# A change to a kernel

A Trainium2 kernel in raw Bass. Each change is traced through the code before it is run; then its result is given, and at the end why.

## The inputs

From the reference program:

~~~python
D_MODEL = 1024
BATCH = 1
SEQ = 256
DEPTH = 2
N_A_LAYERS = DEPTH // 2
N_B_LAYERS = DEPTH - N_A_LAYERS
PLE_DIM = 256
SSM_DIM = D_MODEL
SSM_GROUP_DIM = 16
SSM_GROUPS = SSM_DIM // SSM_GROUP_DIM
SSM_STATE = 64
SSM_CHUNK = 128
N_HEADS = 8
HEAD_DIM = 64
Q_BLOCK = 128
REL_BUCKETS = 32
REL_MAX_EXACT = REL_BUCKETS // 2
REL_MAX_DIST = 128
D_FF = 2816
CONV_WIDTH = 3
NEG_INF = -1e30
EPS = 1e-6
A_HEADS = 8
A_KV_HEADS = 2
A_WIDTH = A_HEADS * HEAD_DIM
A_KV_WIDTH = A_KV_HEADS * HEAD_DIM
IDX_HEADS = 4
IDX_DIM = 64
IDX_SCALE = (IDX_HEADS * IDX_DIM) ** -0.5
TOPK_MAX = 256
POOL_WINDOWS = (2, 4, 8, 16)
POOL_GROUP = 128
POOL_WIDTH = POOL_GROUP * len(POOL_WINDOWS)
EVEN_MIX_WIDTH = A_WIDTH + POOL_WIDTH
EVEN_IN_COLS = A_WIDTH + 2 * A_KV_WIDTH + IDX_HEADS * IDX_DIM + IDX_DIM + IDX_HEADS + POOL_WIDTH
C_HEADS = 16
C_WIDTH = C_HEADS * HEAD_DIM
D_FF_2 = -(-8 * D_MODEL // (3 * 256)) * 256
N_EVEN = (DEPTH + 1) // 2
N_ODD = DEPTH // 2
def setup_inputs(seed=0):
    out = dict(first_inputs(seed))
    for name, value in second_inputs(seed + 1).items():
        if name != "x":
            out[name + "_2"] = value
    return out
def setup_inputs(seed=0):
    import zlib
    import numpy as np
    out = dict(_drawn_inputs(seed))
    spreads = {}
    factors = {'ssm_norm': 3.835,
     'ssm_lambda_re': 8.0,
     'lambda_q1': 3.418,
     'lambda_k1': 4.62,
     'lambda_q2': 2.94,
     'lambda_k2': 4.326,
     'ple_norm': 3.691,
     'ev_q_norm_g_2': 8.0,
     'ev_k_norm_g_2': 8.0}
    for name, (base, spread) in spreads.items():
        noise = np.random.default_rng([zlib.crc32(name.encode()), seed]).standard_normal(out[name].shape)
        drawn = base * np.exp(spread * noise) if base else spread * noise
        out[name] = __import__('jax').numpy.asarray(drawn.astype(out[name].dtype))
    for name, factor in factors.items():
        out[name] = (out[name] * factor).astype(out[name].dtype)
    return out
~~~

## The kernel

This version passes the check below. Parts that the changes do not touch are left out, as marked.

~~~python
import math
from contextlib import ExitStack
import numpy as np
import concourse.bass as bass
from concourse import mybir
P = 128
D = 1024
T = 256
KT = D // P
TT = T // P
FF = 2816
STEPS = FF // (2 * P)
# ... lines 13 to 23 left out
RING = 6
SPLIT = 3
# ... lines 26 to 28 left out
START, BANK, N_SLOTS, _u = {}, {}, 0, 0
for _name, _n in STAGES:
    START[_name], BANK[_name] = N_SLOTS, _u
# ... lines 32 to 48 left out
class Count:
    def __init__(self, sem):
        self.sem, self.n, self.i, self.per = sem, 0, None, 0
    def value(self):
        return self.n if self.i is None else self.i * self.per + self.n
# ... lines 54 to 58 left out
class Counts:
    def __init__(self, eng, sems):
        self.eng, self.sems, self.c = eng, sems, {}
    def of(self, name):
        if name not in self.c:
            self.c[name] = Count(self.sems(name))
        return self.c[name]
    def up(self, ins, name):
        c = self.of(name)
        c.n += 1
        ins.then_inc(c.sem, 1)
    def up_and_wait(self, ins, name):
        self.up(ins, name)
        self.eng.wait_ge(self.of(name).sem, self.of(name).value())
# ... lines 73 to 76 left out
    def wait(self, name, k=1):
        c = self.of(name)
        c.n += k
        self.eng.wait_ge(c.sem, c.value())
# ... lines 81 to 87 left out
def program(nc, a, out):
# ... lines 89 to 91 left out
    with ctx:
        def sb(name, shape, dt=f32):
            return ctx.enter_context(nc.sbuf_tensor(name, shape, dt))
        ring = sb("ring", [P, RING, 2048])
        w_hi = sb("w_hi", [P, SPLIT, 2048], f32r)
        w_lo = sb("w_lo", [P, SPLIT, 2048], f32r)
        x = sb("x", [P, KT, T])
        sq = sb("sq", [P, KT, T])
        par = sb("par", [P, N_COLS])
        rstd = sb("rstd", [P, T])
        tok = sb("tok", [P, 4])
# ... lines 103 to 109 left out
        acc = ctx.enter_context(nc.psum_tensor("acc", [P, 4, 512], f32))
        up = [ctx.enter_context(nc.psum_tensor(f"up{i}", [P, 2, T], f32)) for i in range(2)]
        aux = [ctx.enter_context(nc.psum_tensor(f"aux{i}", [P, 512], f32)) for i in range(2)]
        eps, neg_lam, sub_g, lam_e = little[:, 0:1], little[:, 1:2], little[:, 2:3], little[:, 3:5]
        def pcol(name, lo=0, n=None):
            s, e = COLS[name]
            return par[:, s + lo:(s + lo + n) if n else e]
        ident, ones = pcol("ident"), pcol("ones")
        def gain(name, m):
            return pcol("gain", GAIN[name] * KT + m, 1)
        sems = {}
        def sem(name):
            if name not in sems:
                sems[name] = ctx.enter_context(nc.semaphore(name))
            return sems[name]
        ring_full = [sem(f"ring_full{i}") for i in range(RING)]
        DMAS = ["par", "x", "s5_par", "s5_mat", "s5_c", "s5_t", "pe0", "pe1", "bias_oh", "bias_w",
                "bias_r", "causal", "stickmask", "outd"]
        dma = {n: sem(f"dma_{n}") for n in DMAS}
# ... lines 129 to 141 left out
        (s_cs, s_sn, s_p, s_c, s_b, s_y, s_tmat, s_prep, s_mag, s_phi, s_e, s_t, s_init) = carve(
            (PAIRS, P), (PAIRS, P), (2, 2, 2 * T), (2, PAIRS, 32), (2, KT, P), (2, T), (P,), (3, PAIRS), (PAIRS,),
            (PAIRS,), (3, PAIRS), (2, 2, 2), (2, 2))
# ... lines 145 to 151 left out
        (d_k, d_q, d_v, d_bias, d_tmp, d_sq, d_l, d_a, d_at, d_st) = carve(
            (KT, T), (KT, T), (TT, D), (HEADS, T), (3, 2 * T), (2, 2 * T), (2, 2 * T), (2, T),
            (2, 2 * T), (64,))
        d_oh = mix[0:33, 0:384 + HEADS]
        (e_v, e_k, e_q, e_pl, e_tmp, e_sq, e_l, e_a, e_at, e_mask, e_causal, e_w, e_rel, e_st, e_m8,
         e_out, e_pa, e_cnt, e_pw) = carve(
            (TT, P), (T,), (4, T), (7, T), (3, 2 * T), (2, 2 * T), (2, 2 * T), (2, 2 * T), (4, 2 * T),
            (2, T), (2, T), (TT, 4), (T,), (64,), (8,), (2, T), (4, 16 + T), (4, T), (4, P))
# ... lines 160 to 165 stand in the diff
            return v.rearrange("p e (c t) -> p e c t", c=2)
        def local(table, n, k):
            return table[:, 2 * n:2 * n + 2].unsqueeze(2).broadcast_to([P, 2, k, P])
        def hi(name):
            return opnd[SET[name]][:, 0]
        def lo(name):
            return opnd[SET[name]][:, 1]
        block = ctx.enter_context(nc.Block())
        @block.sync
        def _(sp):
            def load(r, slot):
                sp.dma_start(ring[:, r], a["stream"][slot].rearrange("a p n -> (a p) n")).then_inc(ring_full[r], 16)
            sp.dma_start(par[:], a["par"]).then_inc(dma["par"], 16)
            sp.dma_start(x[:], a["x"]).then_inc(dma["x"], 16)
# ... lines 180 to 182 left out
            with sp.Fori(0, turns) as i:
                for r in range(RING):
                    sp.wait_ge(sem("w_ready"), i * RING + (r + 1))
                    load(r, bass.ds(i * RING + (RING + r), 1))
            for s in range(RING * (turns + 1), N_SLOTS):
                sp.wait_ge(sem("w_ready"), s - RING + 1)
                load(s % RING, slice(s, s + 1))
            c = Counts(sp, sem)
            for m in range(KT):
                c.wait("x_ready", 8 * 9 + 1 if m == 0 else 1)
                sp.dma_start(out[m], x[:, m]).then_inc(dma["outd"], 16)
            sp.wait_ge(dma["outd"], 16 * KT)
        @block.gpsimd
        def _(pool):
            c = Counts(pool, sem)
            def low_part(s, k=0):
                c.wait("w_hi_ready")
# ... lines 200 to 206 stand in the diff
                c.wait("s5_prod", 2)
                c.up(nc.gpsimd.tensor_tensor(m[:, :, 1], r[:, :, 0], m[:, :, 1], ALU.subtract), "s5_sum")
                c.up(nc.gpsimd.tensor_tensor(m[:, :, 0], m[:, :, 0], r[:, :, 1], ALU.add), "s5_sum")
# ... lines 210 to 214 left out
                c.up(nc.gpsimd.tensor_tensor(by_chunk(s_p[:, 0]), local(s_cs, n, 4), by_chunk(z), ALU.mult),
                     "s5_out_pool")
# ... lines 217 to 226 stand in the diff
                c.enter(i, w_hi_ready=RING, w_ready=RING)
                for k in range(RING):
                    low_part(first, k)
                c.leave(turns)
            for s in range(first + turns * RING, N_SLOTS):
                low_part(s)
        @block.scalar
        def _(act):
# ... lines 235 to 237 left out
            def high_part(s, i=None):
                dyn = 0 if i is None else i
                act.wait_ge(ring_full[s % RING], dyn * 16 + 16 * (s // RING + 1))
                if s >= SPLIT:
                    act.wait_ge(sem("mm_done"), dyn * RING + (s - SPLIT + 1))
                c.up(A(w_hi[:, s % SPLIT], ring[:, s % RING], ACT.Copy), "w_hi_ready")
            def high_parts_to(s):
                while ahead[0] <= min(s, N_SLOTS - 1):
                    high_part(ahead[0])
                    ahead[0] += 1
            def new_operand(name, squares=True):
                for m in range(KT):
                    if squares:
                        c.up(A(sq[:, m], x[:, m], ACT.Square), "sq_ready")
                    c.up(A(hi(name)[:, m], x[:, m], ACT.Copy, scale=gain(name, m)), "hi_ready")
            def from_psum(name, m, src, buf, scale=1.0):
                b = buf[:, m % 2]
                if m >= 2:
# ... lines 256 to 266 stand in the diff
            w = s_work
            c.up(A(w[:, 0], s_prep[:, 2], ACT.Exp), "dt")
            c.wait("s5_mu")
# ... lines 270 to 288 stand in the diff
                c.up_and_wait(A(s_cs[:, q], s_sn[:, q], ACT.Sin, scale=TWO_PI / 2), "s5_sin")
# ... lines 290 to 303 stand in the diff
            def operand_tile(name, m):
                c.wait("x_ready")
                c.up(A(sq[:, m], x[:, m], ACT.Square), "sq_ready")
                c.up(A(hi(name)[:, m], x[:, m], ACT.Copy, scale=gain(name, m)), "hi_ready")
            for m in range(KT):
                s = START["glu"] + m
                high_parts_to(s + 2)
                act.wait_ge(sem("mm_done"), s + 1)
# ... lines 312 to 344 left out
            def pe_operand(l):
                act.wait_ge(dma[f"pe{l}"], 16)
# ... lines 347 to 381 left out
            def attn_copy(n, at, per):
# ... lines 383 to 385 left out
                for j in range(per):
                    t = (n // 2) % 2
                    dst = at[:, per * t + j].rearrange("p (k q) -> p k q", k=2)[:, 0:nk, (n % 2) * P:(n % 2) * P + P]
                    c.up(A(dst, src[:, j, 0:nk], ACT.Copy), "at_sb")
            act.dma_start(f_pe[:, 0:2], a["p0"]).then_inc(dma["pe0"], 16)
# ... lines 391 to 393 left out
            S = START["kvq"]
            high_parts_to(S + 2)
            c.wait("mix_free")
# ... lines 397 to 403 stand in the diff
                high_parts_to(S + 4 + n + 2)
                norm_stats(n, d_tmp, d_sq, d_st, None, 8)
            high_parts_to(S + 14)
# ... lines 407 to 422 left out
            for m in range(KT):
                c.wait("o_norm")
                c.up(A(hi("diff")[:, m], sq[:, m], ACT.Copy, scale=sub_g), "hi_ready")
            residual("ffn1", START["wo"])
            act.dma_start(f_pe[:, 0:2], a["p1"]).then_inc(dma["pe1"], 16)
# ... lines 428 to 430 left out
            S = START["evin"]
            high_parts_to(S + 2)
            c.wait("mix_free")
# ... lines 434 to 440 stand in the diff
            high_parts_to(S + 9)
            for m in range(4):
                c.wait("pool_ps")
                from_psum("mixed", m, aux[m % 2][:, 0:T], e_out, pcol("pscale", m, 1))
            for n in range(8 + 2):
# ... lines 446 to 449 left out
                if n >= 5 and n % 2:
                    c.wait("pv")
                    h = (n - 5) // 2
                    from_psum("mixed", 4 + h, aux[h % 2][:, 0:T], e_out)
            c.wait("pv")
            from_psum("mixed", 7, aux[1][:, 0:T], e_out)
            residual("ffn2", START["evout"])
            ffn(2, "odd")
            S = START["qkv"]
            high_parts_to(S + 2)
# ... lines 460 to 466 stand in the diff
            nc.scalar.preload_act_table_set("natural_log_exp_and_others")
            for n in range(STICKS + 5):
                if n < STICKS:
                    c.wait("z_sb")
                    t = k_t[:, n % 2]
                    c.up_and_wait(A(t, k_z[:, n % 4], ACT.Abs), "act_step")
                    c.up_and_wait(A(t, t, ACT.Exp, scale=-1.0), "act_step")
                    c.up(A(t, t, ACT.Ln, bias=1.0), "log1p")
                if 3 <= n < STICKS + 3:
# ... lines 476 to 479 left out
                    c.up(A(k_a[:, h % 2], k_z[:, h % 4], ACT.Exp), "a_sb")
                if n >= 6 and n % 2 == 0:
                    m = n // 2 - 3
                    act.wait_ge(sem("stick_pv"), 2 * m + 2)
                    from_psum("stick", m, aux[m % 2][:, 0:T], k_out)
            residual("ffn3", START["out"])
            ffn(3, None)
        @block.vector
        def _(dve):
            c = Counts(dve, sem)
# ... lines 490 to 506 stand in the diff
            c.up(V.memset(eps, EPS), "eps")
            w = s_work
            lr, li = s_prep[:, 0], s_prep[:, 1]
            def less_whole_turns(dst, src, tmp):
                step(V.tensor_scalar(tmp, src, ROUND, -ROUND, ALU.add, ALU.add))
                step(V.tensor_tensor(dst, src, tmp, ALU.subtract))
            dve.wait_ge(dma["s5_par"], 16)
            c.wait("dt")
            c.up_and_wait(V.tensor_tensor(w[:, 1], lr, w[:, 0], ALU.mult), "s5_mu")
# ... lines 516 to 521 left out
            dve.wait_ge(dma["par"], 16)
            step(V.tensor_tensor(tok[:, 0:2], pcol("lam")[:, 0:2], pcol("lam")[:, 2:4], ALU.mult))
            c.up(V.tensor_scalar(sub_g, pcol("subln"), 1.0 - LAM_INIT, None, ALU.mult), "lam_prod")
            def s5_turns(g):
                q = slice(8 * g, 8 * g + 8)
                step(V.tensor_tensor(s_cs[:, q], s_tmat.unsqueeze(1).broadcast_to([P, 8, P]),
                                     s_phi[:, q].unsqueeze(2).broadcast_to([P, 8, P]), ALU.mult))
                less_whole_turns(s_sn[:, q], s_cs[:, q], s_sn[:, q])
                c.tell("s5_frac")
            def s5_cosines(g):
                q = slice(8 * g, 8 * g + 8)
                c.wait("s5_half")
                step(V.tensor_scalar(s_cs[:, q], s_cs[:, q], -2.0, 1.0, ALU.mult, ALU.add))
                c.tell("s5_tables")
            dve.wait_ge(dma["s5_t"], 16)
# ... lines 537 to 549 stand in the diff
                if s == 2:
                    c.wait("mag")
                    c.wait("s5_sc", 4)
                    step(V.tensor_tensor(w[:, 6], w[:, 5], w[:, 5], ALU.mult))
                    step(V.tensor_scalar(w[:, 6], w[:, 6], -2.0, 1.0, ALU.mult, ALU.add))
                    step(V.tensor_tensor(w[:, 6], w[:, 6], s_mag, ALU.mult))
                    step(V.tensor_scalar(w[:, 6], w[:, 6], -1.0, None, ALU.add))
# ... lines 557 to 572 left out
                    dve.wait_ge(dma["s5_c"], 16)
                    cr, ci, t0, t1 = (s_raw[:, k] for k in range(4))
                    fr = w[:, 9].unsqueeze(2).broadcast_to([P, PAIRS, 32])
                    fi = w[:, 10].unsqueeze(2).broadcast_to([P, PAIRS, 32])
                    step(V.tensor_tensor(t0, cr, fr, ALU.mult))
                    step(V.tensor_tensor(t1, ci, fi, ALU.mult))
                    step(V.tensor_tensor(s_c[:, 0], t0, t1, ALU.subtract))
                    step(V.tensor_tensor(t0, cr, fi, ALU.mult))
                    step(V.tensor_tensor(t1, ci, fr, ALU.mult))
# ... lines 582 to 588 stand in the diff
                if n:
                    c.wait("s5_sum", 2)
                if n >= 3:
                    c.wait("s5_out_pool")
                bu = acc[:, 2 * (n % 2):2 * (n % 2) + 2].rearrange("p e (k t) -> p e k t", t=P)
                c.up(V.tensor_tensor(by_chunk(s_m[:, n % 3]), local(s_cs, n, 4), bu, ALU.mult), "s5_prod")
                c.up(V.tensor_tensor(by_chunk(s_m[:, 3]), local(s_sn, n, 4), bu, ALU.mult), "s5_prod")
            def s5_scans(n):
                z = s_m[:, n % 3]
                def scans(chunk):
# ... lines 599 to 605 left out
                    dve.wait_ge(sem("s5_scanned"), c.of("s5_scanned").value())
# ... lines 607 to 624 left out
            def s5_output(m):
                dve.wait_ge(sem("s5_y"), 2 * m + 2)
                c.up_and_wait(V.scalar_tensor_tensor(s_y[:, 0], sq[:, m], pcol("dskip", m, 1), aux[m % 2][:, 0:T],
                                                     ALU.mult, ALU.add), "s5_ysum")
            def s5_low(m):
                c.wait("hi_ready")
                c.up(V.tensor_tensor(lo("s5")[:, m], s_y[:, 1], hi("s5")[:, m].bitcast(f32), ALU.subtract), "lo_ready")
# ... lines 632 to 646 left out
            for m in range(KT):
                c.wait("gated")
                step(V.tensor_tensor(f_h[:, 0], up[m % 2][:, 0], f_gg[:, 0], ALU.mult))
                c.tell("up_free")
                c.up_and_wait(V.tensor_tensor(x[:, m], x[:, m], f_h[:, 0], ALU.add), "x_ready")
                if m:
                    low_tile("ffn0", m - 1)
            low_tile("ffn0", KT - 1)
            def ffn(l, end):
                S = START[f"ffn{l}"]
                conv = l < 2
# ... lines 658 to 664 stand in the diff
                    us = f_u[:, 0:2, 2:258]
                    if conv:
                        over_rms(us, u)
                        for t in range(2):
# ... lines 669 to 677 left out
                            ins = V.scalar_tensor_tensor(f_c[:, t], f_u[:, t, 0:256], w4[0], f_c[:, t], ALU.mult, ALU.add)
                            if t == 0:
                                c.up_and_wait(ins, "g_ready")
# ... lines 681 to 691 left out
                    c.up_and_wait(V.tensor_tensor(hl, f_h[:, 0], hh.bitcast(f32), ALU.subtract), "h_ready")
# ... lines 693 to 704 left out
                for m in range(KT):
                    if m % 2 == 0:
                        c.wait("acc_bank") if m < KT - 2 else dve.wait_ge(sem("mm_done"), S + 33)
                    c.up_and_wait(V.tensor_tensor(x[:, m], x[:, m], acc[:, m // 2, (m % 2) * T:(m % 2) * T + T],
                                                  ALU.add), "x_ready")
                    if m and end:
                        low_tile(end, m - 1)
                if end:
                    low_tile(end, KT - 1)
            def pe_operand():
                for k in range(2):
                    c.wait("pe_hi")
                    c.up(V.tensor_tensor(opnd[1][:, 1, 6 + k], f_pe[:, k], opnd[1][:, 0, 6 + k].bitcast(f32),
                                         ALU.subtract), "pe_ready")
# ... lines 719 to 725 stand in the diff
                    dve.wait_ge(sem("mm_done"), S + (0 if g == 0 else g + 1) + 1)
                    over_rms(f_u[:, b:b + 2, 2:258], (u0 + g) % 2)
                    c.tell("ple_u")
                    if g == 0:
                        dve.wait_ge(sem("mm_done"), S + 2)
                    c.wait("gated")
                    step(V.tensor_tensor(f_c[:, b:b + 2], f_c[:, b:b + 2],
                                         acc[:, g].rearrange("p (a t) -> p a t", a=2), ALU.mult))
                    for e in range(2):
                        m = 2 * g + e
                        c.up_and_wait(V.tensor_tensor(x[:, m], x[:, m], f_c[:, b + e], ALU.add), "x_ready")
                        if m:
                            low_tile(ends[0], m - 1)
                low_tile(ends[0], KT - 1)
# ... lines 740 to 746 stand in the diff
                    for e in range(2):
                        m = 2 * g + e
                        c.up_and_wait(V.tensor_tensor(x[:, m], x[:, m], up[(u0 + g) % 2][:, e], ALU.add), "x_ready")
                        if m:
                            low_tile(name, m - 1)
                    c.tell("up_free")
                low_tile(name, KT - 1)
            def values(s, u, dst, n):
                dve.wait_ge(sem("mm_done"), s + 1)
                for t in range(TT):
                    step(V.tensor_scalar(dst[:, t], up[u][:, t, 0:n], tok[:, 2 + t:3 + t], None, ALU.mult))
            def head_norm(n, count, S, u0, tmp, st, last):
                if n < count:
                    dve.wait_ge(sem("mm_done"), S + n + 1)
# ... lines 761 to 769 left out
            def softmax_head(n, lbuf, st, bias):
# ... lines 771 to 775 left out
                c.up_and_wait(V.scalar_tensor_tensor(L, S2, HD ** -0.5, bias.unsqueeze(1).broadcast_to([P, 2, nk]),
                                                     ALU.mult, ALU.add), "scores_read")
                c.up(V.tensor_reduce(st[:, 40 + 2 * b:42 + 2 * b], L, AX.X, ALU.max, negate=True), "neg_max")
            def softmax_tail(n, lbuf, abuf, st, diff):
# ... lines 780 to 787 left out
                if diff:
                    step(V.tensor_tensor(r[:, 1:2], r[:, 1:2], neg_lam, ALU.mult))
                    step(V.tensor_scalar(L[:, 1], L[:, 1], r[:, 1:2], None, ALU.mult))
                    c.up(V.scalar_tensor_tensor(abuf[:, b, 0:nk], L[:, 0], r[:, 0:1], L[:, 1], ALU.mult, ALU.add),
# ... lines 792 to 796 left out
                dve.wait_ge(sem("probs"), c.of("probs").value())
            pe_operand()
            ffn(0, "ple0")
            ple(0, ["kv", "q"])
# ... lines 801 to 807 stand in the diff
            c.wait("rstd")
            def diff_normed(n):
                dst = (d_k if n % 2 == 0 else d_q)[:, 2 * (n // 2):2 * (n // 2) + 2]
                c.up_and_wait(V.scalar_tensor_tensor(dst, d_tmp[:, n % 3].rearrange("p (a t) -> p a t", a=2),
                                                     pcol("qk", n % 2, 1),
                                                     acc[:, n % 2].rearrange("p (a t) -> p a t", a=2),
# ... lines 814 to 816 left out
            dve.wait_ge(dma["bias_r"], 16)
            for n in range(2 * HEADS + 1):
                if n < 2 * HEADS:
                    h = n // 2
                    bias = d_bias[:, h, 0:T] if n % 2 else d_bias[:, h, P:T]
# ... lines 822 to 827 left out
            for m in range(KT):
                if m % 2 == 0:
                    c.wait("o_bc")
                c.up_and_wait(V.tensor_tensor(sq[:, m], sq[:, m], acc[:, m // 2, (m % 2) * T:(m % 2) * T + T],
                                              ALU.mult), "o_norm")
                c.wait("hi_ready")
                c.up(V.scalar_tensor_tensor(lo("diff")[:, m], sq[:, m], sub_g, hi("diff")[:, m].bitcast(f32),
                                            ALU.mult, ALU.subtract), "lo_ready")
            residual("ffn1", START["wo"], BANK["wo"])
            pe_operand()
# ... lines 838 to 844 stand in the diff
                step(V.tensor_scalar(e_w[:, t], up[u0 % 2][:, t, P:P + 4], tok[:, 2 + t:3 + t], 1.0 / 16,
                                     ALU.mult, ALU.mult))
            c.tell("up_free")
            c.wait("rstd")
            def even_normed(n):
                src = e_tmp[:, n % 3].rearrange("p (a t) -> p a t", a=2)
                bc = acc[:, n % 2].rearrange("p (a t) -> p a t", a=2)
                if n == 0:
                    step(V.tensor_copy(e_pl[:, 0], src[:, 1]))
                    c.up_and_wait(V.scalar_tensor_tensor(e_k, src[:, 0], pcol("evqk", 0, 1), bc[:, 0],
                                                         ALU.mult, ALU.mult), "qk_ready")
                else:
                    c.up_and_wait(V.scalar_tensor_tensor(e_q[:, 2 * n - 2:2 * n], src, pcol("evqk", 1, 1), bc,
# ... lines 858 to 860 left out
            for n in range(3):
                dve.wait_ge(sem("mm_done"), S + 5 + n)
# ... lines 863 to 873 left out
            dve.wait_ge(dma["causal"], 48)
            for g in range(4):
                step(V.tensor_tensor(e_cnt[:, g], e_cnt[:, g], (e_pa if g % 2 else e_pb)[:, g, 16:], ALU.mult))
            c.up_and_wait(V.tensor_tensor(e_cnt, e_cnt, e_pl[:, 3:7], ALU.subtract), "pooled")
# ... lines 878 to 902 left out
            low_of("mixed", 7, e_out)
            residual("ffn2", START["evout"], BANK["evout"])
# ... lines 905 to 911 stand in the diff
            c.wait("rstd")
            for n in range(8):
                dve.wait_ge(sem("mm_done"), S + 5 + n)
# ... lines 915 to 917 left out
            dve.wait_ge(dma["stickmask"], 32)
# ... lines 919 to 943 left out
        def _(pe):
            c = Counts(pe, sem)
            MM = nc.tensor.matmul
            used = [0]
            def slot_ready(s, i=None):
                pe.wait_ge(sem("w_ready"), s + 1 if i is None else i * 6 + (s + 1))
            def bank(i=None, loop_uses=0):
                u = used[0]
                used[0] += 1
                if u >= 2:
                    pe.wait_ge(sem("up_free"), u - 1 if i is None else i * 4 + (u - 1))
                return up[u % 2]
            def three(o, l_hi, l_lo, r_hi, r_lo, start, stop):
                MM(o, l_hi, r_hi, start=start, stop=False, skip_group_check=True)
                MM(o, l_lo, r_hi, start=False, stop=False, skip_group_check=True)
                return MM(o, l_hi, r_lo, start=False, stop=stop, skip_group_check=True)
            def up_slot(name, s, i=None, fresh=False, tiles=2):
# ... lines 961 to 963 left out
                for k in range(KT):
                    if fresh:
                        c.wait("hi_ready")
# ... lines 967 to 972 left out
            def token_slot(name, s, fresh=False):
# ... lines 974 to 976 left out
                for k in range(KT):
                    if fresh:
                        c.wait("hi_ready")
# ... lines 980 to 985 left out
                c.up(ins, "mm_done")
            def down_slot(s, ops, first, last, i=None, each=False):
                slot_ready(s, i)
                b = s % SPLIT
                for m in range(KT):
                    for k in range(2):
                        w = slice((8 * k + m) * P, (8 * k + m + 1) * P)
                        ins = three(acc[:, m // 2, (m % 2) * T:(m % 2) * T + T], w_hi[:, b, w], w_lo[:, b, w],
                                    opnd[1][:, 0, ops + k], opnd[1][:, 1, ops + k],
                                    first and k == 0 and m % 2 == 0, last and k == 1)
# ... lines 996 to 1014 stand in the diff
            S = START["w_in"]
# ... lines 1016 to 1036 stand in the diff
                c.wait("s5_out_pool")
                if n % 2 == 0 and m >= 2:
                    c.wait("s5_ysum")
                for part, order in ((0, (0, 1)), (1, (1, 0))):
                    for e in range(2):
                        q = 2 * b + e
                        for k in range(2):
                            ins = MM(aux[m % 2][32 * q:32 * q + 32, 0:T], s_c[:, order[k], 2 * n + e],
# ... lines 1045 to 1052 left out
            for n in range(2 * KT + 1):
                if n + 2 < 2 * KT:
                    s5_in(n + 2)
                if n == 0:
                    c.wait("s5_tables", 4)
                if n:
                    s5_out(n - 1)
            S = START["glu"]
            for m in range(KT):
                up_slot("s5", S + m, fresh=(m == 0))
            def ffn(l, name):
                S = START[f"ffn{l}"]
                assert used[0] == BANK[f"ffn{l}"]
# ... lines 1066 to 1072 stand in the diff
                    c.wait("h_ready", 2)
                    ins = down_slot(s, 2 * parity, first, last, i, each)
                    c.up(ins, "mm_done")
# ... lines 1076 to 1079 left out
                with pe.Fori(0, 4) as i:
                    c.enter(i, h_ready=4, mm_done=6)
# ... lines 1082 to 1088 left out
            def ple(l):
                S = START[f"ple{l}"]
                assert used[0] == BANK[f"ple{l}"]
                up_slot(f"ple{l}", S, fresh=True)
                rms()
# ... lines 1094 to 1100 stand in the diff
                c.wait("hn_sq")
                for e in range(2):
                    for t in range(TT):
                        col = 16 * (n % 2) + 4 * t + 2 * e
                        ins = MM(aux[0][:, col:col + 2], sqb[:, n % 2, e * T + t * P:e * T + (t + 1) * P],
# ... lines 1106 to 1117 left out
            def transposes(n, abuf, per):
# ... lines 1119 to 1122 left out
                for j in range(per):
                    for k in range(nk):
                        o = 4 // per * j + k
                        ins = nc.tensor.transpose(up[n % 2][:, o // 2, (o % 2) * P:(o % 2 + 1) * P],
                                                  abuf[:, n % 2, j * T + k * P:j * T + (k + 1) * P], ident)
                c.up(ins, "at_ps")
            def head_values(h, o, v, at, rows):
                MM(o[:, 0:T], v[:, 0], at[:, 0:T], start=True, stop=False, skip_group_check=True)
                return MM(o[:, P:T], v[:, 1], at[:, T + P:2 * T], start=False, stop=True, skip_group_check=True)
            ffn(0, "ffn0")
            ple(0)
            S = START["kvq"]
            assert used[0] == BANK["kvq"]
            token_slot("kv", S, fresh=True)
# ... lines 1137 to 1145 stand in the diff
            c.wait("lo_ready", 8)
            for n in range(8 + 2):
                if n < 8:
# ... lines 1149 to 1187 left out
            for m in range(KT):
                for t in range(TT):
                    ins = MM(acc[:, m // 2, (m % 2) * T + t * P:(m % 2) * T + (t + 1) * P],
                             d_st[:, 16 + 2 * m + t:17 + 2 * m + t].broadcast_to([P, P]), ident,
# ... lines 1192 to 1194 left out
            S = START["wo"]
            assert used[0] == BANK["wo"]
            for g in range(4):
                up_slot("diff", S + g, fresh=(g == 0))
            ffn(1, "ffn1")
            ple(1)
# ... lines 1201 to 1209 stand in the diff
                    if n == 4:
                        c.wait("qk_ready")
                    head_bc(n - 2, e_st)
# ... lines 1213 to 1216 left out
            for qb in range(2):
# ... lines 1218 to 1225 left out
                if qb == 0:
                    c.wait("pooled")
                    for g in range(4):
                        if g >= 2:
                            c.wait("hi_ready")
# ... lines 1231 to 1242 left out
            for n in range(8 + 3):
# ... lines 1244 to 1247 left out
                if n >= 4 and n % 2 == 0:
                    h = n // 2 - 2
                    pe.wait_ge(sem("at_sb"), at0 + 4 * (h + 1))
                    c.wait("hi_ready")
                    for e in range(2):
# ... lines 1253 to 1256 left out
                        ins = MM(o[:, P:T], e_v[:, 1, HD * e:HD * e + HD], at[:, T + P:2 * T], start=False, stop=True,
                                 tile_position=(0, HD * e), skip_group_check=True)
                    c.up(ins, "pv")
            S = START["evout"]
            assert used[0] == BANK["evout"]
            c.wait("hi_ready", 2)
            c.wait("lo_ready", 8)
            for g in range(4):
                up_slot("mixed", S + g)
            ffn(2, "ffn2")
# ... lines 1267 to 1275 stand in the diff
                up_slot("odd", S + 4 + n)
            pe.wait_ge(dma["stickmask"], 32)
            c.wait("stick_qk", 8)
            for n in range(STICKS + 4):
                if n < STICKS:
                    m, r = n // 2, slice(HD * (n % 2), HD * (n % 2) + HD)
                    if n >= 2:
                        c.wait("z_sb")
                    MM(acc[:, n % 2, 0:T], k_k[r, m, 0:P], k_q[r, m, 0:T], start=True, stop=True)
                    c.up(MM(acc[:, n % 2, T:T + P], k_k[r, m, P:T], k_q[r, m, P:T], start=True, stop=True), "z_ps")
# ... lines 1286 to 1295 left out
                if n >= 4:
# ... lines 1297 to 1299 left out
                    if h % 2 == 0 and m >= 2:
                        c.wait("hi_ready")
# ... lines 1302 to 1309 left out
            c.wait("hi_ready", 2)
# ... lines 1311 to 1330 left out
def _stream(i):
    s = [_up(c) for c in _pieces(i["ssm_w_in"][0])]
    glu = i["ssm_w_glu"][0]
# ... lines 1334 to 1432 left out
~~~

## The check

Each version is built for the chip and then run in the instruction-level simulator with its race detector on. The run must end, and the outputs must be finite and agree with the reference within bounds. A version can fail by a data race, a semaphore race, a deadlock, NaN or inf, wrong values, a read of memory that it has not written, or a refusal by the build. The simulator fills memory that was never written with NaN and refuses most reads of bytes that still belong to an earlier tile.

## Change 1, to the kernel above

~~~diff
--- before.py
+++ after.py
@@ -160,6 +160,7 @@
         e_pb = mix[:, 3328:3328 + 4 * (16 + T)].rearrange("p (a b) -> p a b", a=4)
         (k_k, k_q, k_v, k_mask, k_tri, k_z, k_t, k_b, k_a, k_out) = carve(
             (KT, T), (KT, T), (TT, D), (384,), (P,), (4, 384), (2, 384), (2, 384), (2, 384), (2, T))
+        b_hi, b_lo = (v[:, START["w_in"] + 2].rearrange("p (r m c) -> p r m c", r=2, m=KT) for v in (w_hi, w_lo))
         def by_chunk(v):
             return v.rearrange("p e k (c t) -> p e (k c) t", c=2)
         def chunks(v):
@@ -200,7 +201,9 @@
                 r, b = (s + k) % RING, (s + k) % SPLIT
                 c.up(nc.gpsimd.tensor_tensor(w_lo[:, b], ring[:, r], w_hi[:, b].bitcast(f32), ALU.subtract),
                      "w_ready")
-            for s in range(START["glu"]):
+            c.wait("w_hi_ready")
+            c.wait("w_ready")
+            for s in range(1, START["glu"]):
                 low_part(s)
             def sums(n):
                 m, r = s_m[:, n % 3], s_m[:, 3]
@@ -217,10 +220,12 @@
             for n in range(2 * KT + 1):
                 if n < 2 * KT:
                     sums(n)
-                if n in (5, 8, 11):
-                    low_part(START["glu"] + n // 3 - 1)
+                if n == KT:
+                    low_part(START["glu"])
                 if n:
                     products(n - 1)
+            for s in range(START["glu"] + 1, START["glu"] + SPLIT):
+                low_part(s)
             first = START["glu"] + SPLIT
             turns = (N_SLOTS - first) // RING
             with pool.Fori(0, turns) as i:
@@ -256,11 +261,14 @@
                     act.wait_ge(sem("lo_ready"), KT * UNIT[name] + m - 1)
                 c.up_and_wait(A(b, src, ACT.Copy, scale=scale), "act_step")
                 c.up(A(hi(name)[:, m], b, ACT.Copy), "hi_ready")
-            def rms():
+            def rms(tokens=False):
+                nc.scalar.preload_act_table_set("natural_log_exp_and_others")
                 c.wait("ssq")
-                c.up(A(tok[:, 0:2], aux[0][:, 0:2], ACT.Sqrt, scale=1.0 / D, bias=eps), "rms")
-                c.wait("rstd_bc")
-                c.up(A(rstd[:], aux[1][:, 0:T], ACT.Copy), "rstd")
+                c.up_and_wait(A(rstd[:], aux[1][:, 0:T], ACT.Ln, scale=1.0 / D, bias=eps), "act_step")
+                c.up(A(rstd[:], rstd[:], ACT.Exp, scale=-0.5), "rstd")
+                if tokens:
+                    c.up_and_wait(A(tok[:, 2:4], aux[0][:, 0:2], ACT.Ln, scale=1.0 / D, bias=eps), "act_step")
+                    c.up(A(tok[:, 2:4], tok[:, 2:4], ACT.Exp, scale=-0.5), "rstd_tok")
             act.dma_start(s_prep, a["s5_par"]).then_inc(dma["s5_par"], 16)
             act.dma_start(s_tmat, a["tmat"]).then_inc(dma["s5_t"], 16)
             act.wait_ge(dma["s5_par"], 16)
@@ -270,19 +278,21 @@
             c.up(A(s_mag, w[:, 1], ACT.Exp), "mag")
             act.wait_ge(dma["par"], 16)
             act.wait_ge(dma["x"], 16)
-            new_operand("ssm")
-            high_parts_to(0)
+            for m in range(KT):
+                c.up(A(hi("ssm")[:, m], x[:, m], ACT.Copy, scale=gain("ssm", m)), "hi_ready")
+            high_parts_to(1)
+            for m in range(KT):
+                c.up(A(sq[:, m], x[:, m], ACT.Square), "sq_ready")
             act.dma_start(s_raw[:, 0:2, :, :], a["s5_c"]).then_inc(dma["s5_c"], 16)
             act.dma_start(s_b, a["s5_b"]).then_inc(dma["s5_mat"], 16)
-            high_parts_to(1)
             c.wait("lam_sum")
             c.up(A(lam_e, aux[1][:, 0:2], ACT.Exp), "lam_exp")
+            high_parts_to(2)
             c.wait("s5_turn")
             c.up(A(w[:, 4], s_phi, ACT.Sin, scale=TWO_PI), "s5_sc")
             c.up(A(w[:, 5], s_phi, ACT.Sin, scale=TWO_PI / 2), "s5_sc")
             c.up(A(s_e[:, 2], w[:, 12], ACT.Sin, scale=TWO_PI), "s5_sc")
             c.up(A(w[:, 13], w[:, 12], ACT.Sin, scale=TWO_PI / 2), "s5_sc")
-            high_parts_to(2)
             def s5_tables(g):
                 q = slice(8 * g, 8 * g + 8)
                 c.wait("s5_frac")
@@ -290,14 +300,23 @@
                 c.up(A(s_sn[:, q], s_sn[:, q], ACT.Sin, scale=TWO_PI), "s5_sin")
                 c.up(A(s_cs[:, q], s_cs[:, q], ACT.Square), "s5_half")
             s5_tables(0)
-            s5_tables(1)
             c.wait("eps")
             rms()
             high_parts_to(3)
-            s5_tables(2)
-            s5_tables(3)
-            high_parts_to(START["glu"] + SPLIT - 1)
+            for g in range(1, 4):
+                s5_tables(g)
+            act.wait_ge(dma["s5_mat"], 16)
+            act.wait_ge(sem("mm_done"), 3)
+            c.up(A(b_hi, s_b, ACT.Copy), "b_hi")
+            c.wait("s5_c_ready")
             for m in range(KT):
+                act.wait_ge(sem("up_free"), m // 2 + 1)
+                c.up(A(hi("s5")[:, m], sq[:, m], ACT.Copy), "u_hi")
+            high_parts_to(START["glu"])
+            for m in range(KT):
+                if m == KT - 1:
+                    act.wait_ge(sem("s5_bu"), 2 * KT)
+                    high_parts_to(START["glu"] + SPLIT - 1)
                 c.wait("s5_ysum")
                 c.up_and_wait(A(s_y[:, 1], s_y[:, 0], ACT.Gelu_apprx_tanh), "act_step")
                 c.up(A(hi("s5")[:, m], s_y[:, 1], ACT.Copy), "hi_ready")
@@ -397,7 +416,7 @@
             act.dma_start(d_oh, a["bias_oh"]).then_inc(dma["bias_oh"], 16)
             c.wait("bias_sb")
             act.dma_start(a["scratch"], d_sq[0:HEADS, 0, 0:384].unsqueeze(1).broadcast_to([HEADS, P, 384])).then_inc(dma["bias_w"], 16)
-            rms()
+            rms(True)
             act.wait_ge(dma["bias_w"], 16)
             act.dma_start(d_bias, a["scratch_toeplitz"]).then_inc(dma["bias_r"], 16)
             for n in range(8 + 1):
@@ -434,7 +453,7 @@
             act.dma_start(e_causal, a["causal"]).then_inc(dma["causal"], 16)
             act.dma_start(e_cnt, a["count"]).then_inc(dma["causal"], 16)
             act.dma_start(e_pw, a["pool_w"]).then_inc(dma["causal"], 16)
-            rms()
+            rms(True)
             for n in range(3 + 1):
                 high_parts_to(S + 1 + n + 2)
                 norm_stats(n, e_tmp, e_sq, e_st, None, 3)
@@ -460,7 +479,7 @@
             c.wait("mix_free")
             act.dma_start(k_mask, a["stickmask"]).then_inc(dma["stickmask"], 16)
             act.dma_start(k_tri, a["tri"]).then_inc(dma["stickmask"], 16)
-            rms()
+            rms(True)
             for s in range(S, S + 12):
                 high_parts_to(s + 2)
             high_parts_to(S + 14)
@@ -490,17 +509,22 @@
             V = nc.vector
             def step(ins):
                 c.up_and_wait(ins, "dve_step")
-            def low_tile(name, m):
+            def low_tile(name, m, squares=True):
                 c.wait("hi_ready")
                 c.up(V.scalar_tensor_tensor(lo(name)[:, m], x[:, m], gain(name, m), hi(name)[:, m].bitcast(f32),
                                             ALU.mult, ALU.subtract), "lo_ready")
+                if squares:
+                    add_square(m)
             def low_of(name, m, buf):
                 c.wait("hi_ready")
                 c.up(V.tensor_tensor(lo(name)[:, m], buf[:, m % 2], hi(name)[:, m].bitcast(f32), ALU.subtract),
                      "lo_ready")
-            def rms():
-                c.wait("rms")
-                c.up_and_wait(V.reciprocal(tok[:, 2:4], tok[:, 0:2]), "rstd_tok")
+            def add_square(m):
+                c.wait("sq_ready")
+                if m > 1:
+                    dve.wait_ge(sem("sq_sum"), c.of("sq_sum").value())
+                if m:
+                    c.up(V.tensor_tensor(sq[:, 0], sq[:, 0], sq[:, m], ALU.add), "sq_sum")
             def over_rms(dst, u):
                 c.up_and_wait(V.tensor_tensor(dst, up[u][:], rstd[:].unsqueeze(1).broadcast_to([P, 2, T]), ALU.mult),
                               "up_free")
@@ -537,13 +561,16 @@
             s5_turns(0)
             dve.wait_ge(dma["x"], 16)
             for m in range(KT):
-                low_tile("ssm", m)
+                low_tile("ssm", m, squares=False)
+            c.wait("w_hi_ready")
+            c.up(V.tensor_tensor(w_lo[:, 0], ring[:, 0], w_hi[:, 0].bitcast(f32), ALU.subtract), "w_ready")
+            for m in range(KT):
+                add_square(m)
             s5_turns(1)
             c.wait("lam_exp")
             step(V.tensor_tensor(neg_lam, little[:, 4:5], little[:, 3:4], ALU.subtract))
             step(V.tensor_scalar(neg_lam, neg_lam, -LAM_INIT, None, ALU.add))
             s5_turns(2)
-            rms()
             s5_turns(3)
             c.wait("rstd")
             for s in range(4):
@@ -582,7 +609,12 @@
                     c.up_and_wait(V.tensor_tensor(s_c[:, 1], t0, t1, ALU.add), "s5_c_ready")
                 dve.wait_ge(sem("mm_done"), START["w_in"] + s + 1)
                 over_rms(sq[:, 2 * s:2 * s + 2], s % 2)
+            c.wait("b_hi")
+            c.up(V.tensor_tensor(b_lo, s_b, b_hi.bitcast(f32), ALU.subtract), "b_lo")
             for g in range(4):
+                c.wait("u_hi", 2)
+                q = slice(2 * g, 2 * g + 2)
+                c.up(V.tensor_tensor(lo("s5")[:, q], sq[:, q], hi("s5")[:, q].bitcast(f32), ALU.subtract), "u_lo")
                 s5_cosines(g)
             def s5_products(n):
                 c.wait("s5_bu")
@@ -658,7 +690,6 @@
                 if conv:
                     for t in range(2):
                         step(V.memset(f_u[:, t, 0:2], 0.0))
-                rms()
                 c.wait("rstd")
                 def tile(s, k, u, i, n, parity, part):
                     dve.wait_ge(sem("mm_done"), s + k + 1 if i is None else i * 6 + (s + k + 1))
@@ -719,7 +750,6 @@
             def ple(l, ends):
                 S = START[f"ple{l}"]
                 u0 = BANK[f"ple{l}"]
-                rms()
                 c.wait("rstd")
                 for g in range(4):
                     b = 2 * (g % 2)
@@ -740,7 +770,7 @@
                 c.tell("mix_free")
                 for name in ends[1:]:
                     for m in range(KT):
-                        low_tile(name, m)
+                        low_tile(name, m, squares=False)
             def residual(name, S, u0):
                 for g in range(4):
                     dve.wait_ge(sem("mm_done"), S + g + 1)
@@ -801,7 +831,7 @@
             S, u0 = START["kvq"], BANK["kvq"]
             c.wait("bias_ps")
             c.up(V.tensor_copy(d_sq[0:HEADS, 0, 0:384], aux[0][0:HEADS, 0:384]), "bias_sb")
-            rms()
+            c.wait("rstd_tok")
             for g in range(4):
                 values(S + g, (u0 + g) % 2, d_v[:, :, g * 256:(g + 1) * 256], 256)
                 c.tell("up_free")
@@ -838,7 +868,7 @@
             ffn(1, "ple1")
             ple(1, ["even"])
             S, u0 = START["evin"], BANK["evin"]
-            rms()
+            c.wait("rstd_tok")
             dve.wait_ge(sem("mm_done"), S + 1)
             for t in range(TT):
                 step(V.tensor_scalar(e_v[:, t], up[u0 % 2][:, t, 0:P], tok[:, 2 + t:3 + t], None, ALU.mult))
@@ -905,7 +935,7 @@
             ffn(2, "odd")
             c.tell("mix_free")
             S, u0 = START["qkv"], BANK["qkv"]
-            rms()
+            c.wait("rstd_tok")
             for g in range(4):
                 values(S + g, (u0 + g) % 2, k_v[:, :, g * 256:(g + 1) * 256], 256)
                 c.tell("up_free")
@@ -996,19 +1026,13 @@
                     if each and m % 2 and m < KT - 1:
                         c.up(ins, "acc_bank")
                 return ins
-            def rms():
-                c.wait("sq_ready", 8)
-                for t in range(TT):
-                    for k in range(KT):
-                        ins = MM(aux[0][:, t:t + 1], sq[:, k, t * P:(t + 1) * P], ones[:, 0:1],
-                                 start=(k == 0), stop=(k == KT - 1))
+            def rms(tokens=False):
+                c.wait("sq_sum", KT - 1)
+                ins = MM(aux[1][:, 0:T], ones, sq[:, 0], start=True, stop=True)
+                if tokens:
+                    for t in range(TT):
+                        ins = MM(aux[0][:, t:t + 1], sq[:, 0, t * P:(t + 1) * P], ones[:, 0:1], start=True, stop=True)
                 c.up(ins, "ssq")
-            def rms_out():
-                c.wait("rstd_tok")
-                for t in range(TT):
-                    ins = MM(aux[1][:, t * P:(t + 1) * P], tok[:, 2 + t:3 + t].broadcast_to([P, P]), ident,
-                             start=True, stop=True)
-                c.up(ins, "rstd_bc")
             pe.wait_ge(dma["par"], 16)
             c.wait("lam_prod")
             c.up(MM(aux[1][:, 0:2], ones, tok[:, 0:2], start=True, stop=True), "lam_sum")
@@ -1016,21 +1040,20 @@
             up_slot("ssm", S, fresh=True)
             rms()
             up_slot("ssm", S + 1)
-            rms_out()
             up_slot("ssm", S + 2)
             up_slot("ssm", S + 3)
-            pe.wait_ge(dma["s5_mat"], 16)
-            c.wait("s5_c_ready")
+            c.wait("b_lo")
             def s5_in(n):
                 m, b = n // 2, n % 2
-                if n % 2 == 0:
-                    pe.wait_ge(sem("up_free"), m // 2 + 1)
+                if n % 4 == 0:
+                    c.wait("u_lo")
                 if n >= 2:
                     c.wait("s5_prod", 2)
                 for e in range(2):
                     r = slice(32 * (2 * b + e), 32 * (2 * b + e) + 32)
                     for k in range(2):
-                        ins = MM(acc[:, 2 * b + e, k * T:(k + 1) * T], s_b[r, k, m], sq[r, m], start=True, stop=True)
+                        ins = three(acc[:, 2 * b + e, k * T:(k + 1) * T], b_hi[r, k, m], b_lo[r, k, m],
+                                    hi("s5")[r, m], lo("s5")[r, m], True, True)
                 c.up(ins, "s5_bu")
             def s5_out(n):
                 m, b = n // 2, n % 2
@@ -1066,7 +1089,6 @@
                 up_slot(name, S, fresh=True)
                 rms()
                 up_slot(name, S + 1)
-                rms_out()
                 up_slot(name, S + 2)
                 up_slot(name, S + 3)
                 def down(s, parity, first=False, last=False, i=None, each=False):
@@ -1094,7 +1116,6 @@
                 c.wait("pe_ready", 2)
                 ins = down_slot(S + 1, 6, True, True)
                 c.up(ins, "mm_done")
-                rms_out()
                 for g in range(1, 4):
                     up_slot(f"ple{l}", S + g + 1)
             def head_stats(n, sqb):
@@ -1137,9 +1158,8 @@
             pe.wait_ge(dma["bias_oh"], 16)
             c.up(MM(aux[0][0:HEADS, 0:384], d_oh[:, 384:384 + HEADS], d_oh[:, 0:384], start=True, stop=True), "bias_ps")
             c.wait("bias_sb")
-            rms()
+            rms(True)
             token_slot("kv", S + 1)
-            rms_out()
             token_slot("kv", S + 2)
             token_slot("kv", S + 3)
             c.wait("hi_ready", 8)
@@ -1201,9 +1221,8 @@
             S = START["evin"]
             assert used[0] == BANK["evin"]
             token_slot("even", S, fresh=True)
-            rms()
+            rms(True)
             up_slot("even", S + 1)
-            rms_out()
             for n in range(1, 6):
                 up_slot("even", S + 1 + n)
                 if 2 <= n <= 4:
@@ -1267,9 +1286,8 @@
             S = START["qkv"]
             assert used[0] == BANK["qkv"]
             token_slot("odd", S, fresh=True)
-            rms()
+            rms(True)
             token_slot("odd", S + 1)
-            rms_out()
             token_slot("odd", S + 2)
             token_slot("odd", S + 3)
             for n in range(8):
~~~

### Trace

1. The hunks in order.
- Views `b_hi`/`b_lo` over slot 2 of `w_hi`/`w_lo`.
- Pool skips the low part of slot 0, waits once on `w_hi_ready` and `w_ready`, and runs slot 4 at n == 8 and slots 5 and 6 after the loop.
- ACT `rms` becomes Ln then Exp from `aux[1]`, plus `aux[0]` into `tok[:, 2:4]` for tokens.
- ACT prologue: the eight scaled copies, then `high_parts_to(1)`, then the squares; `lam_exp` stays after them; new `b_hi` and `u_hi`.
- DVE: `add_square` sums into `sq[:, 0]`, low part of slot 0, `b_lo`, `u_lo`; its `rms` is gone.
- PE: one ones-matmul into `aux[1][:, 0:T]`, `rms_out` is gone, and `s5_in` uses `three`.

2. View shape: r=2, m=8 and 2048 elements give c=128. `s_b` is carved as (2, KT, P), so the shapes match. `START["w_in"]` is defined in left-out lines, but `range(START["glu"])` for the four `w_in` slots and the `s + 1` waits fit 0 and 4. The index is 2, inside SPLIT = 3.

3. Can `b_hi` overwrite weights still in use? ACT does `act.wait_ge(sem("mm_done"), 3)`, so slots 0, 1 and 2 have been consumed. Pool's low part of slot 2 preceded that matmul through `w_ready`. The next user of buffer 2 is slot 5. ACT takes it after `act.wait_ge(sem("s5_bu"), 2 * KT)`, so all 16 `s5_in` groups are complete. Slot 4 uses buffer 1 and slot 6 buffer 0. `b_lo` on DVE follows `c.wait("b_hi")`, and pool's low part of slot 5 follows ACT's slot 5. These reuses are ordered.

4. Does the wait for 16 `s5_bu` deadlock? PE issues `s5_in(15)` in trip n=13, before `s5_out(12)`. ACT reaches m=7 after `s5_ysum` number 7, which needs `s5_y` at 14, that is `s5_out(13)`. `s5_in(15)` comes earlier on PE. Pool's slot 4 at n=8 needs `w_hi_ready` 5, which ACT gives before its m loop. Slots 5 and 6 are needed only in `glu`. No cycle shows.

5. Semaphore `w_ready` now has two writers. DVE makes the first increment; pool does `c.wait("w_ready")` to reach 1 before adding its own. Value 1 therefore means slot 0 and value 2 means slot 1. Pool's `w_hi_ready` count also moves by one for slot 0. SP reloads ring 0 only at `w_ready` 1, after DVE's read. DVE's read of `ring[:, 0]` is covered by ACT's `ring_full` wait through `w_hi_ready`.

6. Squares: ACT raises `sq_ready` eight times. At m=1 DVE adds `sq[:, 1]` to `sq[:, 0]`; for m=2 to 7 it first waits for the previous `sq_sum`. Seven increments per round match `c.wait("sq_sum", KT - 1)`. The Trainium skill says a same-engine read after write needs a semaphore; that wait supplies it. The column sum over 128 partitions by `ones` gives the full sum in every partition, and exp(-0.5 ln(v)) is 1/sqrt(v). The `eps` wait remains in front of ACT's first `rms`.

7. Removed waits: PE lost `dma["s5_mat"]` and `s5_c_ready`. It now waits for `b_lo`, which DVE raises after `s5_c_ready` and after `b_hi`, itself behind ACT's DMA wait. `up_free` moved to ACT before `u_hi`, and `u_lo` follows two `u_hi`. `s5_in(n)` waits for one `u_lo` at n = 0, 4, 8 and 12, each covering two tiles. The `s_c` and operand reads are ordered.

8. Another removed wait: PE's `rstd_tok` before writing `aux[1]`. Who else uses `aux[1]` early? PE writes it in `c.up(MM(aux[1][:, 0:2], ones, tok[:, 0:2], ...), "lam_sum")`. ACT reads it in `c.up(A(lam_e, aux[1][:, 0:2], ACT.Exp), "lam_exp")`. In the version before, the next PE write of `aux[1]` was in `rms_out`, after `rstd_tok`; DVE raised that after `c.wait("lam_exp")`. So the read was closed by that chain.

9. What precedes the new write `MM(aux[1][:, 0:T], ones, sq[:, 0], ...)`? PE's waits after the `lam_sum` matmul are these.
- `up_slot("ssm", S, fresh=True)`: `slot_ready(0)` is `w_ready` 1, from DVE after `w_hi_ready` 1. ACT does that in `high_parts_to(1)`, before `lam_exp`.
- The fresh `hi_ready` waits come from ACT copies, also before `lam_exp`; the matching low tiles on DVE depend on those same copies.
- `bank()` with u=0 waits for nothing.
- `c.wait("sq_sum", 7)`: DVE's last add needs `sq_ready` 8, raised by ACT's squares.

10. On ACT the order is squares, two `dma_start`, `c.wait("lam_sum")`, `lam_exp`. So `sq_ready` 8 comes before the `lam_exp` read. On DVE `add_square(7)` comes before `s5_turns(1)` and `c.wait("lam_exp")`. No term of PE's condition contains the completion of `lam_exp`. PE may write `aux[1][:, 0:256]` while ACT reads columns 0 and 1 of the same bank. ACT's own wait for `lam_sum` orders only the first write before the read, not the read before the second write.

11. Does timing hide it? The slot 0 matmuls and seven adds usually take longer than one small Exp, so the value of `lam_e` is probably right. That is a schedule, not an order; a detector based on semaphores sees an unordered read and write. The Trainium skill also names a PE write beside an ACT read of one bank and quadrant as a collision.

12. Later rounds, briefly. `rstd` is rewritten after `ssq`, which follows DVE's `sq_sum`, itself after DVE's previous `over_rms`. Before `ffn2`, ACT's last `aux[1]` read in `from_psum("mixed", 7, ...)` precedes `hi_ready`, which PE waits for. `aux[0]` in `kvq` follows `bias_sb`. These close.

13. The slot reuse, counts and arithmetic hold up. The fault is the unordered pair on `aux[1]` in the prologue: ACT's `lam_exp` read against PE's first sum-of-squares write. It exists on every schedule as a missing order and is met early. The forecast is a data race.

Verdict before the run: it fails with a data race (chance of passing: 13 in 100).

### Result

The version failed with a data race.

~~~text
PsumBankConflict: PSUM bank conflict (core 0): PE WRITE(aux1) and the earlier Activation READ(aux1) both use PSUM bank 7, partitions 0-31, and nothing orders them: the earlier instruction is Activation instruction #25 and engine PE is only synchronized with Activation instructions through #22.
Prior Instruction I-339 : ACT Activation wait:S[lam_sum]>=1 out=[dt.float32@little_set+3:[[8, 128], [1, 2]]] in=[dt.float32@aux1_set:[[512, 128], [1, 2]], 0, 1, 0] func=ActivationFunctionType.Exp  update:S[lam_exp]++1
Current Instruction I-5442 :  PE Matmult wait:S[sq_sum]>=7 out=[dt.float32@aux1_set:[[512, 128], [1, 256]]] in=[dt.float32@sq_set:[[2048, 128], [1, 256]], dt.float32@par_set+461:[[719, 128], [1, 128]]] start_tensor_calc=True stop_tensor_calc=True tile_size=(128, 128) tile_position=(0, 0)  update:S[ssq]++1
~~~

## Trying a fix

Steps 8 to 10 found this: Activation #25 is the `lam_exp` read of `aux1`, the Matmult with `S[sq_sum]>=7` is PE's first `rms` write, and PE is synchronized only through Activation #22. PE must wait for `lam_exp` at that one call.

~~~diff
--- before.py
+++ after.py
@@ -1039,4 +1039,5 @@
             S = START["w_in"]
             up_slot("ssm", S, fresh=True)
+            c.wait("lam_exp")
             rms()
             up_slot("ssm", S + 1)
~~~

PE now writes `aux[1]` only after the read that raises `lam_exp` has completed. ACT reaches that read after `lam_sum`, which PE raised before slot 0, and nothing ahead of it needs PE's `rms`, so no cycle arises. The count is one. The remaining risk is a second fault behind the first: operand sets chosen in left-out lines, `b_hi` reuse, or the tolerance of the split `s5_in` product. Chance of passing: 80 in 100.

The patched version passed the check.

The run confirms that the added wait closes the reported conflict and that no other fault shows in the check; the patched version was not run on a chip. The patch cures the fault. Only PE's first `rms()` and what PE issues after it now wait for `lam_exp`; that gives up their overlap with this one read. Every part of the change stays. The printed code shows no other place to mend.

## Why change 1 failed

In the passing kernel the first reuse of `aux[1]` stood in `rms_out`, behind `rstd_tok`, which DVE raised after its own `c.wait("lam_exp")`. The change took that chain away. The deciding rule is in the message and on the Trainium skill's PSUM page: two engines on one bank and quadrant must be ordered.

On a chip an overlap raises `PSUM_COLLISION` and can give wrong reads, and an early write would replace the sum. The slot 0 matmuls and the adds make an overlap unlikely; not run.

The trace in hindsight. The forecast of a data race was right, and by the real cause. Steps 8 to 10 decided it and hold: the lost `rstd_tok` chain, PE's remaining waits, and ACT's order of squares before `lam_exp`. The recount holds as well: seven `sq_sum`, `s5_in(15)` in trip 13, `s5_y` at 14, slots 5 and 6 in buffers 2 and 0.

Step 9 rested on left-out lines of `up_slot`, step 2 on the unprinted `START`, and step 12 skipped unprinted users of `aux`. The pass of the patched version settles, for the checker, the doubts over slot 2's reuse, the two writers of `w_ready` and the wait for 16 `s5_bu`.

To carry over. When a change removes a matmul group and its wait and writes the same PSUM bank earlier, list every earlier read or write of that bank, in the same quadrants, on other engines, and check that a wait left on PE covers the completion of each, directly or through a chain of waits.
